# A change to a kernel

A Trainium2 kernel in raw Bass. Each change is traced through the code before it is run; then its result is given, and at the end why.

## The inputs

From the reference program:

~~~python
D_MODEL = 1024
BATCH = 1
SEQ = 1024
DEPTH = 2
GRID_W = 64
CTX_LEN = 256
N_MIXERS = 2
D_RNN = 1024
RG_HEADS = 8
RG_BLOCK = D_RNN // RG_HEADS
RG_CONV = 4
RG_C = 8.0
POOL_WINDOWS = (2, 4, 8, 16)
N_POOL_GROUPS = len(POOL_WINDOWS)
POOL_GROUP = D_MODEL // N_POOL_GROUPS
D_FF = 3 * D_MODEL
FFN_CONV = 3
N_MOD = 6
N_RG_LAYERS = (DEPTH + 1) // 2
N_POOL_LAYERS = DEPTH // 2
EPS = 1e-6
kernel_name = "hybrid_rglru_pool_dit_trunk"
_drawn_inputs = setup_inputs
def setup_inputs(seed: int = 0) -> dict:
    key = jax.random.key(seed)
    ks = iter(jax.random.split(key, 32))
    f32 = jnp.float32
    def nrm(shape, scale):
        return jax.random.normal(next(ks), shape, f32) * scale
    a0 = jax.random.uniform(next(ks), (N_RG_LAYERS, 2, D_RNN), f32, 0.9, 0.999)
    return {
        "x": nrm((BATCH, SEQ, D_MODEL), 1.0),
        "c": nrm((BATCH, D_MODEL), 1.0),
        "ctx": nrm((BATCH, CTX_LEN, D_MODEL), 1.0),
        "c_ctx": nrm((D_MODEL,), 1.0),
        "ada_w": nrm((DEPTH, D_MODEL, N_MOD * D_MODEL), 0.5 * D_MODEL ** -0.5),
        "ada_b": nrm((DEPTH, N_MOD * D_MODEL), 0.01),
        "norm_pre_mix": 1.0 + nrm((DEPTH, D_MODEL), 0.05),
        "norm_post_mix": 1.0 + nrm((DEPTH, D_MODEL), 0.05),
        "norm_pre_ffn": 1.0 + nrm((DEPTH, D_MODEL), 0.05),
        "norm_post_ffn": 1.0 + nrm((DEPTH, D_MODEL), 0.05),
        "rg_w_in": nrm((N_RG_LAYERS, D_MODEL, 2 * D_RNN), D_MODEL ** -0.5),
        "rg_conv_w": nrm((N_RG_LAYERS, RG_CONV, D_RNN), RG_CONV ** -0.5),
        "rg_conv_b": nrm((N_RG_LAYERS, D_RNN), 0.01),
        "rg_gate_a_w": nrm((N_RG_LAYERS, 2, RG_HEADS, RG_BLOCK, RG_BLOCK), RG_BLOCK ** -0.5),
        "rg_gate_a_b": nrm((N_RG_LAYERS, 2, D_RNN), 0.01),
        "rg_gate_x_w": nrm((N_RG_LAYERS, 2, RG_HEADS, RG_BLOCK, RG_BLOCK), RG_BLOCK ** -0.5),
        "rg_gate_x_b": nrm((N_RG_LAYERS, 2, D_RNN), 0.01),
        "rg_lambda": jnp.log(a0) - jnp.log1p(-a0),
        "rg_w_out": nrm((N_RG_LAYERS, D_RNN, D_MODEL), D_RNN ** -0.5),
        "pool_w": nrm((N_POOL_LAYERS, N_POOL_GROUPS, POOL_GROUP, POOL_GROUP), POOL_GROUP ** -0.5),
        "pool_b": nrm((N_POOL_LAYERS, D_MODEL), 0.01),
        "pool_scale": 1.0 + nrm((N_POOL_LAYERS, D_MODEL), 0.1),
        "ffn_w_up": nrm((DEPTH, D_MODEL, 2 * D_FF), D_MODEL ** -0.5),
        "ffn_conv_w": nrm((DEPTH, FFN_CONV, D_FF), FFN_CONV ** -0.5),
        "ffn_conv_b": nrm((DEPTH, D_FF), 0.01),
        "ffn_w_down": nrm((DEPTH, D_FF, D_MODEL), D_FF ** -0.5),
    }
def setup_inputs(seed=0):
    import zlib
    import numpy as np
    out = dict(_drawn_inputs(seed))
    spreads = {}
    factors = {'ctx': 4.244,
     'norm_post_mix': 2.679,
     'norm_post_ffn': 2.917,
     'rg_conv_b': 6.093,
     'rg_gate_a_b': 39.289,
     'rg_gate_x_b': 23.543,
     'pool_b': 8.0,
     'ffn_conv_b': 8.0}
    for name, (base, spread) in spreads.items():
        noise = np.random.default_rng([zlib.crc32(name.encode()), seed]).standard_normal(out[name].shape)
        drawn = base * np.exp(spread * noise) if base else spread * noise
        out[name] = __import__('jax').numpy.asarray(drawn.astype(out[name].dtype))
    for name, factor in factors.items():
        out[name] = (out[name] * factor).astype(out[name].dtype)
    return out
~~~

## The kernel

This version passes the check below. Parts that the changes do not touch are left out, as marked.

~~~python
from contextlib import ExitStack
import concourse.bass as bass
from concourse import mybir
P = 128
D = 1024
T = 1024
NC_ = 256
KT = D // P
HF = 512
NH = 8
FJ = 3 * D // P
GW = 64
# ... lines 13 to 38 left out
def build_trunk(nc, xT, ctxT, params, ada, wA, wB, wC, gatew, poolw, poolcnt, ident_in, outT):
    with ExitStack() as top:
# ... lines 41 to 57 left out
        raw = {"A": rawA, "B": sb("rawB", [P, D]), "C": rawC}
        W_hi = {s: sb(f"W{s}_hi", [P, D], F32R) for s in "ABC"}
        W_lo = {"A": sb("WA_lo", [P, D], F32R), "B": sb("WB_lo", [P, D], F32R), "C": WC_lo}
# ... lines 61 to 90 left out
        X, = overlay(64, ("X", [P, KT, T]))
# ... lines 92 to 128 left out
        def ready_at(name, t, first=False):
            return nth(READY_FIRST if first else READY_ORDER, name, t)
        def unit_at(s, L, j=0):
            return N_STD + (2 * L + j if s == "A" else L)
        def raw_at(s, L, j=0):
# ... lines 134 to 161 left out
        t_raw, t_hi, t_lo, t4_lo = sem("t_raw"), sem("t_hi"), sem("t_lo"), sem("t4_lo")
# ... lines 163 to 192 left out
        scan_ctx, scan_done, ysum_made, gy_made = sem("scan_ctx"), sem("scan_done"), sem("ysum_made"), sem("gy_made")
        u_evac, tap_done, conv_a, conv_done = sem("u_evac"), sem("tap_done"), sem("conv_a"), sem("conv_done")
        gelu_done, f_mul, f_hi, f_ready = sem("gelu_done"), sem("f_mul"), sem("f_hi"), sem("f_ready")
        d_done, d_added, d_copied = sem("d_done"), sem("d_added"), sem("d_copied")
        tile_affine, band_step, band_ready = sem("tile_affine"), sem("band_step"), sem("band_ready")
        cols_full, cols_made = sem("cnt_cols_full"), sem("cnt_cols_made")
        cols_step, cols_ready = sem("cnt_cols_step"), sem("cnt_cols_ready")
        z_done, zt_hi, zt_lo = sem("z_done"), sem("zt_hi"), sem("zt_lo")
        cdiag_step, pool_evac, pool_biased = sem("cnt_diag_made"), sem("pool_evac"), sem("pool_biased")
        last_mul, last_hi, last_ready = sem("last_f_mul"), sem("last_f_hi"), sem("last_f_ready")
        cnt_full = [sem(f"cnt_full{g}") for g in range(4)]
        poolw_full, pool_mm, out_done = sem("poolw_full"), sem("pool_mm"), sem("out_done")
        block = top.enter_context(nc.Block())
        def col(name, n=0, w=1):
            c = _COLS[name] + n
            return par[:, bass.ds(c, w)]
        def flat(banks):
            return banks.rearrange("p a b -> p (a b)")
        def hs(h):
            return slice(h * HF, h * HF + HF)
        H_BASE = {0: 0, 1: 16, 2: 32, 4: 48}
        GATED = [(h, k) for h in range(2) for k in range(KT - 1)] + [(0, KT - 1), (1, KT - 1)]
        LO_POOL = [(0, 0), (0, 1), (1, 0), (1, 1), (1, 2)]
        LO_DVE = [(0, k) for k in range(2, KT)] + [(1, k) for k in range(3, KT)]
        def gated_at(h, k):
            return H_BASE[1] + GATED.index((h, k)) + 1
        FILL = {0: 0, 1: 2, 3: 4}
        AFFINE_BASE = {0: 0, 1: 8, 3: 16}
        BOX_TILES = (6, 7, 4, 5, 2, 3, 0, 1) + tuple(range(KT))
        def cnt_diag(n):
            b = n % 6
            return (W_hi["C"][:], spare[:, 0:D], spare[:, D:2 * D])[b // 2][:, b % 2 * HF:b % 2 * HF + HF]
        def form(q, h):
            if (q, h) == (4, 0):
# ... lines 227 to 240 stand in the diff
        def odds_to(q, h):
            return adds_to(q, h, 0, 2)
        def both_to(q, h):
            return trees_to(q, h)
        def trees_to(q, h):
            return sum(form(n, h) == "tree" for n in range(q))
        def square_slot(q, h, p):
            if q in (1, 2):
                return (sq1, sq2)[q - 1][:, p], 0
            if q in (4, 6) and h == 0:
                return (sq4[:, p % 4] if q == 4 else sq6[:, p]), 0
            if q % 2 == 0 and q:
                return (acc + tuple(S))[p % 4], p // 4 * HF
            return acc[p] if p < 2 else S[p % 2], h * HF
        def square_cols(q, h, p):
            src, at = square_slot(q, h, p)
            return src[:, at:at + HF]
        def ssq_bank(q, h):
            return 2 if q in (3, 7) else 6 + h if q == 4 else 4 + h
        def rb_bank(q, h):
            return 3 if q in (3, 7) and h == 0 else 6 + h
        def wait_h(eng, fill, h, k):
            eng.wait_ge(h_ready[k % 2], 8 * (fill // 2) + 4 * h + k // 2 + 1)
        def wait_new(eng, i, h, m):
            eng.wait_ge(x_new[m % 2], 8 * i + 4 * h + m // 2 + 1)
        @block.sync
        def _(sp_):
            def load_raw(s, n):
                if not (isinstance(n, int) and n == 0):
                    sp_.wait_ge(w_ready[s], n)
                if s != "C" and isinstance(n, int) and n >= NH + REPEATED:
                    n -= REPEATED
                sp_.dma_start(raw[s][:], {"A": wA, "B": wB, "C": wC}[s][n]).then_inc(raw_full[s], 16)
# ... lines 274 to 331 left out
            for n in range(NH + 2, N_STD + 1):
                load_raw("A", n)
                load_raw("B", n)
                if n == NH + 4:
                    sp_.wait_ge(gy_made, NH)
                    for i in range(4):
                        load_x(i, X, res_full)
# ... lines 339 to 344 left out
            def save_x(i, h):
                for q in range(4):
                    wait_new(sp_, i, h, 2 * q)
                    wait_new(sp_, i, h, 2 * q + 1)
                    sp_.dma_start(outT[:, 2 * q:2 * q + 2, hs(h)], X[:, 2 * q:2 * q + 2, hs(h)])\
                       .then_inc(x_saved[q // 2], 16)
            def reload_x(L):
# ... lines 352 to 354 left out
                for h in range(2):
                    for q in range(4):
                        sp_.dma_start(X[:, 2 * q:2 * q + 2, hs(h)], outT[:, 2 * q:2 * q + 2, hs(h)])\
# ... lines 358 to 420 left out
            for h in range(2):
                for m in range(KT):
                    wait_new(sp_, 3, h, m)
                    sp_.dma_start(outT[:, m, hs(h)], X[:, m, hs(h)]).then_inc(out_done, 16)
            sp_.wait_ge(out_done, 16 * 2 * KT)
        @block.tensor
        def _(pe):
# ... lines 428 to 471 left out
            def square_sums(q, h):
                last, total = square_slot(q, h, KT - 1), square_slot(q, h, 0)
                kind = form(q, h)
                if kind == "chain":
                    end = chain_end(q, h)
                    if q % 2 == 0:
                        for p in range(end, KT):
                            pe.wait_ge(sq_made[h], 8 * q + p + 1)
                            column_sums(q, h, *square_slot(q, h, p), p == end, False)
                    pe.wait_ge(sum_even[h], evens_to(q + 1, h))
                    column_sums(q, h, *total, q == 1 or end == KT, q != 1 or end == KT)
                    if q == 1 and end < KT:
                        pe.wait_ge(sq_made[h], 8 * q + KT)
                        column_sums(q, h, *last, False, True)
                elif kind == "late":
                    for n in range(4):
                        if n < 2:
                            pe.wait_ge((sum_even, sum_odd)[n][h], (evens_to, odds_to)[n](q + 1, h))
                        else:
                            pe.wait_ge(sq_made[h], 8 * q + n + 5)
                        column_sums(q, h, *square_slot(q, h, n if n < 2 else n + 4), n == 0, n == 3)
                elif kind == "tree":
                    pe.wait_ge(sum_last[h], trees_to(q + 1, h))
                    column_sums(q, h, *total, True, True)
                else:
                    pe.wait_ge(acc_copied, 1)
                    column_sums(q, h, *total, True, True)
# ... lines 499 to 510 left out
            def norm(q, h):
                square_sums(q, h)
# ... lines 513 to 600 left out
            for m in range(KT):
# ... lines 602 to 604 left out
                for k in range(KT):
# ... lines 606 to 610 left out
                    if (m, k) == (1, 3):
                        square_sums(1, 0)
                    if (m, k) == (1, 7):
                        spread(1, 0)
                    if (m, k) == (5, 5):
                        square_sums(2, 0)
# ... lines 617 to 645 left out
            def down_last(L):
# ... lines 647 to 665 left out
                for n in range(6, 2 * KT):
# ... lines 667 to 673 left out
                    if n == 9:
                        square_sums(q, 0)
                    if n == 11:
                        spread(q, 0)
                square_sums(q, 1)
# ... lines 679 to 708 left out
                else:
                    pe.wait_ge(d_added, d_count(L, 8 * (c - 1)))
                if L == 0 and not first:
                    pe.wait_ge(ada_added, NH + j)
                    ada_columns(4 * NH + 2 * j - 2, 2, ps[:, 0, 0:2])
                quarter("S4", t, first)
                quarter("S1", t, first)
                pe.wait_ge(t1_made, t)
                quarter("S2", t, first)
                pe.wait_ge(up_added, added_at("u0", t))
                quarter("S3", t, first)
                pe.wait_ge(up_added, added_at("u2", t))
                quarter("22", t, first)
                if not last:
                    down(L, j - 1)
            def first_pair(L, h):
                a, b, c = ("A", AB01), ("B", AB45), ("C", AB23)
                joint = 6 if h else 0 if L == 0 else KT
                order = [(u, k) for k in range(joint) for u in (a, b)]
                order += [(u, k) for u in (a, b) for k in range(joint, KT)]
                order += [(c, k) for k in range(KT)]
                for (s, banks), k in order:
                    if k == 0 and s == "C":
                        pe.wait_ge(extra_ready, L + 2)
                        if L == 0:
                            pe.wait_ge(y_evac, 2 * KT)
                    elif k == 0:
                        pe.wait_ge(w_ready[s], unit_at(s, L) + 1)
                    wait_h(pe, 2 + 2 * L, h, k)
                    if (L, h, s) == (0, 0, "A"):
                        if k == 0:
                            pe.wait_ge(y_evac, KT + 5)
                        if k == 3:
# ... lines 742 to 748 stand in the diff
                        mm.then_inc(extra_done if s == "C" else unit_done[s], 1)
            def ffn(L):
                first_pair(L, 0)
                if L == 0:
                    pe.wait_ge(cols_full, 16)
                    pe.matmul(ps[:, 6, 8:8 + 4 * KT], cnt_row[0:4 * KT], ident[0:4 * KT, 0:4 * KT],
                              start=True, stop=True).then_inc(cols_made, 1)
                    ada_columns(4 * NH + 2, 2, ps[:, 6, 0:2])
                norm(2 + 4 * L, 1)
                first_pair(L, 1)
                pe.wait_ge(w_ready["A"], unit_at("A", L, 1) + 1)
                if L == 0:
                    pe.wait_ge(ada_added, NH + 2)
                for k in range(KT):
                    mm = product("A", k * P, [piece(AB67, H_hi, H_lo, k, h) for h in range(2)], k == 0, k == KT - 1)
                mm.then_inc(unit_done["A"], 1)
                if L == 0:
                    pe.wait_ge(u_evac, 2)
                    ada_direct(ps[:, 3, 0:2])
                down(L, 0)
                ffn_step(L, 2)
                with pe.Fori(3, FJ - 1) as j:
                    ffn_step(L, j)
                ffn_step(L, FJ - 1)
                down_last(L)
            ffn(0)
            add_squares(4, 0, range(2, KT))
            norm(4, 0)
            def z_tile(i, hook=False):
                b = 2 * (i % 3)
                if i == 0:
                    pe.wait_ge(poolw_full, 16)
                if i >= 3:
                    pe.wait_ge(zt_lo, i - 2)
# ... lines 783 to 800 left out
                if n >= 4:
                    pe.wait_ge(pool_evac, n - 3)
                if n % 2 == 0:
                    pe.wait_ge(cdiag_step, n // 2 + 1)
                own = range(4 * h, 4 * h + 4)
                def less_count(z, i, **flags):
                    c = (i - 4 * h) * P
                    return pe.matmul(out[:, c:c + P], z[:, i, mt * P:mt * P + P], cnt_diag(n // 2)[:, c:c + P],
                                     **flags)
                for i in own:
                    less_count(ZT_hi, i, start=i == 4 * h, stop=False)
                for i in range(KT):
                    first = 2 * i - w // 2 + 1
                    r0, r1 = max(first, 8 * h), min(first + w + 1, 8 * h + 8)
                    if r0 >= r1:
                        continue
                    at = BAND_AT[g] + (r0 - first) * GW
                    for z in (ZT_hi, ZT_lo):
                        pe.matmul(out[:, (r0 - 8 * h) * GW:(r1 - 8 * h) * GW], z[:, i, mt * P:mt * P + P],
                                  band[:, at:at + (r1 - r0) * GW], start=False, stop=False)
                for i in own:
                    mm = less_count(ZT_lo, i, start=False, stop=i == own[-1])
                mm.then_inc(pool_mm, 1)
            for i in range(3):
                z_tile(i)
            square_sums(4, 1)
            z_tile(3, hook=True)
            for i in range(4, KT):
                z_tile(i)
            for n in range(2 * KT):
                window_sums(n)
                if n == 9:
                    square_sums(5, 0)
                if n == 10:
# ... lines 835 to 841 stand in the diff
            A = act.activation
            def round_hi(s, n):
                act.wait_ge(raw_full[s], 16 * n + 16)
                if not (isinstance(n, int) and n == 0):
                    act.wait_ge(unit_done[s], n)
                A(W_hi[s][:], raw[s][:], ACT.Copy).then_inc(w_hi[s], 1)
            def round_down(L, j):
                n = DN * L + j
                act.wait_ge(raw_full["C"], 16 * n + 16)
                if not (isinstance(n, int) and n == 0):
                    act.wait_ge(d_done, 8 * (FJ * L + j))
                A(W_hi["C"][:], raw["C"][:], ACT.Copy).then_inc(w_hi["C"], 1)
            def round_op(name, L, j):
                t = step_at(L, j)
                dst, _, at = OPS[name]
                if name in ("S1", "S2", "S4"):
                    act.wait_ge(made, made_at(name, t))
                    src, src_at = So_raw, at
                else:
                    s = "A" if name[0] == "1" else "B"
                    src, src_at = raw[s], at
                    act.wait_ge(raw_full[s], 16 * raw_at(s, L, j) + 16)
                    if name == "S3":
                        act.wait_ge(made, made_at("S3", t))
                    if isinstance(j, int) and j == 2:
                        act.wait_ge(unit_done[s], unit_at(s, L, 1) + 1)
                    else:
                        act.wait_ge(op_done, done_at(name, t - 1))
                A(dst[:, at:at + HF], src[:, src_at:src_at + HF], ACT.Copy).then_inc(op_hi, 1)
            def square(q, h, p, src, scale=1.0, bias=0.0):
                if q in (1, 2):
                    if h == 1 and p == 0:
                        act.wait_ge(ssq_done[0], q + 1)
                elif q in (4, 6):
# ... lines 876 to 889 left out
            def fill_h(i, L, ffn_part, h, ks=range(KT)):
                for k in ks:
# ... lines 892 to 1010 left out
            def squares_x(q, i, h, ms):
                for m in ms:
                    wait_new(act, i, h, m)
                    square(q, h, m, X[:, m, hs(h)])
            def fill_ffn(L, h, ks=range(KT)):
                act.wait_ge(coef_ready, 2 + 2 * L)
                fill_h(1 + 2 * L, L, 1, h, ks)
            for m in range(KT):
# ... lines 1019 to 1022 left out
                if m == 5:
                    fill_ffn(0, 0, (0, 1))
                if m == 6:
                    fill_ffn(0, 0, (4, 5))
# ... lines 1027 to 1029 left out
                if m == KT - 1:
                    fill_ffn(0, 0, (6, 7))
# ... lines 1032 to 1040 left out
                if m == 5:
                    fill_ffn(0, 0, (2, 3))
# ... lines 1043 to 1046 left out
            fill_ffn(0, 1)
            def round_t(L, n):
                for k in range(KT // 2):
                    act.wait_ge(t_raw, 16 * L + (0, 8, 4, 12)[n] + k + 1)
# ... lines 1051 to 1056 left out
                A(S[0][:], S[0][:], ACT.Gelu_apprx_tanh).then_inc(gelu_done, 1)
            def copy_p1(t):
                act.wait_ge(op_done, done_at("11", t))
                if isinstance(t, int) and t % UP == 1:
                    act.wait_ge(t4_lo, 4 * (t // UP) + 4)
                if not (isinstance(t, int) and t == 1):
                    act.wait_ge(up_added, added_at("u2", t - 1))
                A(t1[:], ps[:, OUT["11"]], ACT.Copy).then_inc(t1_made, 1)
            def copy_u(L, j, banks):
                if j:
                    act.wait_ge(extra_done, L + 1)
                else:
                    act.wait_ge(unit_done["A"], unit_at("A", L) + 1)
                if FJ * L + j:
                    act.wait_ge(conv_done, FJ * L + j)
                A(Ub[:, 1:T + 1], flat(banks), ACT.Copy).then_inc(u_evac, 1)
                act.wait_ge(u_evac, 2 * L + j + 1)
                if j:
                    act.wait_ge(f_mul, DN * L + j)
                tap(L, j)
            def round_f(L, j):
                act.wait_ge(f_mul, DN * L + j + 1)
                A(F_hi[:], S[1][:], ACT.Copy).then_inc(f_hi, 1)
            def ffn_first(L):
                round_second(L)
                copy_u(L, 0, AB01)
                round_t(L, 0)
                gelu(L, 0)
                round_t(L, 2)
                round_f(L, 0)
                round_down(L, 0)
                copy_u(L, 1, AB23)
                round_t(L, 1)
                if L == 0:
# ... lines 1091 to 1102 stand in the diff
                gelu(L, 1)
                copy_down(L, 7)
                act.wait_ge(unit_done["A"], unit_at("A", L, 1) + 1)
                round_t(L, 3)
                for name in ("S3", "22"):
                    round_op(name, L, 2)
            def copy_down(L, m):
                act.wait_ge(d_done, 8 * FJ * L + m + 1)
                A(Y[:, m], flat((AB01, AB45, AB23)[m % 3]), ACT.Copy).then_inc(d_copied, 1)
            def ffn_step(L, j):
                t = step_at(L, j)
                static = isinstance(j, int)
                last = static and j == FJ - 1
                round_f(L, j - 1)
                copy_p1(t)
                round_down(L, j - 1)
                if not last:
                    round_op("11", L, j + 1)
                    round_op("12", L, j + 1)
                    round_op("S1", L, j + 1)
                else:
                    act.wait_ge(last_full, 16 * L + 16)
                    act.wait_ge(op_done, done_at("12", t))
                    A(W_hi["A"][:], raw["B"][:], ACT.Copy).then_inc(lastw_hi, 1)
                act.wait_ge(up_added, added_at("u1", t))
                act.wait_ge(f_mul, DN * L + j)
                tap(L, j)
                if not last:
                    round_op("S2", L, j + 1)
                    round_op("S4", L, j + 1)
                    round_op("S3", L, j + 1)
                    round_op("22", L, j + 1)
                gelu(L, j)
                if not last:
# ... lines 1137 to 1162 left out
            def z_hi(i):
                act.wait_ge(z_done, i + 1)
                A(ZT_hi[:, i], flat((AB01, AB23, AB45)[i % 3]), ACT.Copy).then_inc(zt_hi, 1)
            squares_x(4, 1, 0, (0, 1))
            norm_root(3, 1)
            squares_x(4, 1, 0, range(2, KT))
            act.wait_ge(acc_done, KT)
            A(square_cols(4, 0, 0), ps[:, 5], ACT.Copy).then_inc(acc_copied, 1)
            norm_root(4, 0)
            act.wait_ge(coef_ready, 4)
            squares_x(4, 1, 1, (0, 1))
            affine(0)
            squares_x(4, 1, 1, (2, 3))
            z_hi(0)
            squares_x(4, 1, 1, range(4, KT))
            z_hi(1)
            z_hi(2)
            norm_root(4, 1)
            affine(1)
            for i in range(3, KT):
                z_hi(i)
            act.wait_ge(d_done, 8 * FJ)
            for s in "AB":
                act.wait_ge(raw_full[s], 16 * raw_at(s, 1) + 16)
                A(W_hi[s][:], raw[s][:], ACT.Copy).then_inc(w_hi[s], 1)
            for n in range(2 * KT):
                h, mt = n // KT, BOX_TILES[n]
                act.wait_ge(pool_evac, n + 1)
                square(5, h, n % KT, Y[:, mt, hs(h)], col("pool_scale", mt), pbs[:, mt:mt + 1])
                A(Y[:, mt, hs(h)], Y[:, mt, hs(h)], ACT.Identity, scale=col("pool_scale", mt),
                  bias=pbs[:, mt:mt + 1]).then_inc(pool_biased, 1)
                if n == 9:
                    norm_root(5, 0)
                if n in (12, 13):
                    squares_x(6, 2, 0, ((0, 1), range(2, KT))[n - 12])
            norm_root(6, 0)
            round_extra(1)
            norm_root(5, 1)
            fill_ffn(1, 0)
            squares_x(6, 2, 1, range(KT))
            norm_root(6, 1)
            fill_ffn(1, 1)
            ffn(1)
        @block.gpsimd
        def _(pool):
            TT = pool.tensor_tensor
            def lo_of_unit(s, n):
                pool.wait_ge(w_hi[s], n + 1)
                TT(W_lo[s][:], raw[s][:], W_hi[s][:].bitcast(F32), ALU.subtract).then_inc(w_ready[s], 1)
            def lo_of_extra(L):
                pool.wait_ge(extra_hi, L + 2)
                TT(W_lo["C"][:], raw["C"][:], W_hi["C"][:].bitcast(F32), ALU.subtract).then_inc(extra_ready, 1)
            def lo_of_odd(i, h, ks=range(1, KT, 2)):
                for k in ks:
                    pool.wait_ge(h_hi, H_BASE[FILL[i]] + 8 * h + k + 1)
                    TT(H_lo[:, k, hs(h)], Y[:, k, hs(h)], H_hi[:, k, hs(h)].bitcast(F32), ALU.subtract)\
                        .then_inc(h_ready[1], 1)
            def odd_sum(q, h, p):
                pool.wait_ge(sq_made[h], 8 * q + p + 1)
                if p > 3:
                    pool.wait_ge(sum_odd[h], odds_to(q, h) + p // 2 - 1)
                to = square_cols(q, h, 1)
                TT(to, to, square_cols(q, h, p), ALU.add).then_inc(sum_odd[h], 1)
            def odd_sums(q, h):
                for p in (3, 5):
                    odd_sum(q, h, p)
            def ada_product(e):
                if isinstance(e, int) and e == 1:
                    pool.wait_ge(e1_full, 16)
                    dst = E_first
                else:
                    pool.wait_ge(e_full, 16 if isinstance(e, int) and e == 0 else 16 * (e - 1))
                    dst = E
                TT(dst[:], dst[:], silu_c[:, :, 0:1].to_broadcast([P, KT, P]), ALU.mult).then_inc(e_mul, 1)
            def add_odd(i, h, ms):
                for m in ms:
# ... lines 1239 to 1243 left out
                    TT(X[:, m, hs(h)], X[:, m, hs(h)], Y[:, m, hs(h)], ALU.add).then_inc(x_new[1], 1)
# ... lines 1245 to 1259 left out
            def fill_ffn(L, h):
                if h == 1 - L:
                    pool.wait_ge(ssq_done[1], 2)
                    pool.memset(Ub[:, 0:1], 0.0)
                    pool.memset(Ub[:, T + 1:T + 2], 0.0)
                lo_of_odd(1 + 2 * L, h)
# ... lines 1266 to 1328 left out
            fill_ffn(0, 1)
# ... lines 1330 to 1434 left out
            fill_ffn(1, 0)
            add_odd(2, 1, (1, 3, 5, 7))
            fill_ffn(1, 1)
            ffn(1)
        @block.vector
        def _(dve):
            TT, STT, TS = dve.tensor_tensor, dve.scalar_tensor_tensor, dve.tensor_scalar
            def even_sum(q, h, p):
                dve.wait_ge(sq_made[h], 8 * q + p + 1)
                if p > 2:
                    dve.wait_ge(sum_even[h], evens_to(q, h) + p // 2 - 1)
                to = square_cols(q, h, 0)
                TT(to, to, square_cols(q, h, p), ALU.add).then_inc(sum_even[h], 1)
            def merge_sums(q, h):
                total, odd = square_cols(q, h, 0), square_cols(q, h, 1)
                dve.wait_ge(sum_even[h], evens_to(q, h) + 3)
                dve.wait_ge(sum_odd[h], odds_to(q, h) + 2)
                TT(total, total, odd, ALU.add).then_inc(sum_both[h], 1)
            def last_sum(q, h):
                total = square_cols(q, h, 0)
                dve.wait_ge(sum_both[h], both_to(q, h) + 1)
                dve.wait_ge(sq_made[h], 8 * q + 8)
                TT(total, total, square_cols(q, h, KT - 1), ALU.add).then_inc(sum_last[h], 1)
            def chain_sums(q, h, ps_):
                for p in ps_:
                    dve.wait_ge(sq_made[h], 8 * q + p + 1)
                    if p > 1:
                        dve.wait_ge(sum_even[h], evens_to(q, h) + p - 1)
                    to = square_cols(q, h, 0)
                    TT(to, to, square_cols(q, h, p), ALU.add).then_inc(sum_even[h], 1)
            def even_sums(q, h):
                for p in range(2, KT, 2):
                    even_sum(q, h, p)
                merge_sums(q, h)
                last_sum(q, h)
# ... lines 1470 to 1475 left out
            def ada_sum(p, i):
# ... lines 1477 to 1480 left out
                dve.tensor_reduce(red[:, i], src[:].rearrange("p k m -> p m k"), mybir.AxisListType.X, ALU.add)\
# ... lines 1482 to 1510 left out
            def scale_tiles(i, q, h, src, fill=True, ks=range(KT)):
                dve.wait_ge(rb_done[h], q + 1)
                for k in ks:
                    STT(Y[:, k, hs(h)], src[:, k, hs(h)], cA[:, i, k:k + 1], ps[:, rb_bank(q, h)],
                        ALU.mult, ALU.mult).then_inc(x_scaled, 1)
                    if fill and k % 2:
                        e = k - 1
                        c = {0: 0, 1: 24, 3: 72}[i] + e
                        dve.wait_ge(h_hi, H_BASE[FILL[i]] + 8 * h + e + 1)
                        STT(H_lo[:, e, hs(h)], Y[:, e, hs(h)], M[:, c:c + 1], H_hi[:, e, hs(h)].bitcast(F32),
                            ALU.add, ALU.subtract).then_inc(h_ready[0], 1)
            def gate_tiles(i, q, h, ms):
                dve.wait_ge(rb_done[h], q + 1)
                for m in ms:
                    STT(Y[:, m, hs(h)], Y[:, m, hs(h)], cG[:, i, m:m + 1], ps[:, rb_bank(q, h)],
                        ALU.mult, ALU.mult).then_inc(y_scaled, 1)
                    if m % 2:
# ... lines 1528 to 1532 left out
                        TT(X[:, m - 1, hs(h)], X[:, m - 1, hs(h)], Y[:, m - 1, hs(h)], ALU.add)\
# ... lines 1534 to 1596 left out
            scale_tiles(0, 0, 0, Y)
            scale_tiles(0, 0, 1, Y)
# ... lines 1599 to 1661 left out
            chain_sums(1, 0, range(1, KT))
# ... lines 1663 to 1669 left out
            chain_sums(2, 0, range(1, KT))
            chain_sums(1, 1, range(1, 4))
            norm_scale(2, 0)
            chain_sums(1, 1, (4,))
            scale_tiles(1, 2, 0, X, ks=range(6))
            chain_sums(1, 1, (5, 6))
            scale_tiles(1, 2, 0, X, ks=(6, 7))
# ... lines 1677 to 1682 left out
            chain_sums(2, 1, range(1, chain_end(2, 1)))
            norm_scale(2, 1)
            scale_tiles(1, 2, 1, X)
# ... lines 1686 to 1703 left out
            def add_down_last(L):
                i, q = 1 + 2 * L, 3 + 4 * L
                for n in range(2 * KT):
# ... lines 1707 to 1714 left out
                    if n in (3, 5, 7):
                        even_sum(q, 0, n - 1)
                    if n == 7:
                        merge_sums(q, 0)
                    if n == 8:
                        last_sum(q, 0)
                    if n in (11, 13):
                        even_sum(q, 1, n - 9)
# ... lines 1723 to 1729 left out
                    norm_scale(4, 0)
            def right_raws(L):
                i, a, half = 1 + 2 * L, 48 * L + 24, KT // 2
                dve.wait_ge(x_scaled, 16 * i + 16)
                dve.wait_ge(affine_made, AFFINE_BASE[i] + 8)
                def minus(out, x, y):
                    return TT(out, x, y, ALU.subtract)
                for k in range(half):
                    minus(T_raw[0][k], Y[:, k, hs(1)], Y[:, k, hs(0)]).then_inc(t_raw, 1)
                dve.wait_ge(x_saved[1], 64 * (L + 1))
                for k in range(half):
                    if k == 2:
                        taps(L, 0)
                    if k % 2:
                        minus(T_raw[2][k], Y[:, k + half, hs(1)], Y[:, k, hs(1)]).then_inc(t_raw, 1)
                    else:
                        STT(T_raw[2][k], Y[:, k + half, hs(1)], dM[:, k:k + 1], Y[:, k, hs(1)],
                            ALU.add, ALU.subtract).then_inc(t_raw, 1)
                gated(L, 0)
                dve.wait_ge(x_saved[0], 64 * (L + 1))
                for k in range(half):
                    dve.wait_ge(t_raw, 16 * L + half + k + 1)
                    if k % 2:
                        TT(T_raw[1][k], T_raw[2][k], Y[:, k, hs(0)], ALU.add).then_inc(t_raw, 1)
                    else:
                        STT(T_raw[1][k], Y[:, k, hs(0)], M[:, a + k:a + k + 1], T_raw[2][k],
                            ALU.add, ALU.add).then_inc(t_raw, 1)
                for k in range(half):
                    dve.wait_ge(t_raw, 16 * L + 2 * half + k + 1)
                    if k % 2:
                        minus(T_raw[3][k], T_raw[1][k], Y[:, k + half, hs(0)]).then_inc(t_raw, 1)
                    else:
                        c = a + k + half
# ... lines 1763 to 1770 stand in the diff
            def conv_left(L, j):
                c = FJ * L + j
                dve.wait_ge(tap_done, c + 1)
                STT(S[0][:], Ub[:, 0:T], col("ffn_conv_w", 72 * L + j), S[0][:], ALU.mult, ALU.add)\
                    .then_inc(conv_a, 1)
            def conv_right(L, j):
                c = FJ * L + j
                dve.wait_ge(conv_a, c + 1)
                STT(S[0][:], Ub[:, 2:T + 2], col("ffn_conv_w", 72 * L + 48 + j), S[0][:], ALU.mult, ALU.add)\
                    .then_inc(conv_done, 1)
            def taps(L, j):
                conv_left(L, j)
                conv_right(L, j)
            def gated(L, j):
                dve.wait_ge(gelu_done, FJ * L + j + 1)
                if isinstance(j, int) and j < 2:
                    if j:
                        dve.wait_ge(unit_done["A"], unit_at("A", L, 1) + 1)
                        dve.wait_ge(d_done, 8 * (FJ * L + j))
                    else:
                        dve.wait_ge(unit_done["B"], unit_at("B", L) + 1)
                    TT(S[1][:], S[0][:], flat(AB67 if j else AB45), ALU.mult).then_inc(f_mul, 1)
                else:
                    dve.wait_ge(d_done, 8 * (FJ * L + j))
                    dve.wait_ge(up_added, added_at("v0", step_at(L, j)))
                    TT(S[1][:], S[0][:], V[:], ALU.mult).then_inc(f_mul, 1)
            def ffn_first(L):
                if L == 0:
                    dve.wait_ge(cols_made, 1)
                    dve.wait_ge(ada_out, NH + 2)
                    dve.reciprocal(cc[:, 1], ps[:, 6, 8:8 + 4 * KT]).then_inc(cols_step, 1)
                    add_ada_bias(ps[:, 6, 0:2], 48, 2, NH + 2)
                right_raws(L)
                if L == 0:
# ... lines 1805 to 1811 stand in the diff
                static = isinstance(j, int)
                first, last = static and j == 2, static and j == FJ - 1
                p = {name: ps[:, OUT[name]] for name in OPS}
                u_0, u_1 = Ub[:, 1:HF + 1], Ub[:, HF + 1:T + 1]
                if not first:
# ... lines 1817 to 1823 stand in the diff
                if L == 0:
                    if not first:
                        add_ada_bias(ps[:, 0, 0:2], 46 + 2 * j, 2, NH + 1 + j)
                    ada_sum(j, 0)
                dve.wait_ge(op_done, done_at("S2", t))
                TT(U2[:], t1[:], p["S2"], ALU.add).then_inc(up_added, 1)
                dve.wait_ge(up_added, added_at("u2", t))
                dve.wait_ge(op_done, done_at("S1", t))
                TT(u_1, U2[:], p["S1"], ALU.add).then_inc(up_added, 1)
                dve.wait_ge(up_added, added_at("u1_part", t))
                dve.wait_ge(op_done, done_at("S4", t))
                TT(u_1, u_1, p["S4"], ALU.add).then_inc(up_added, 1)
                dve.wait_ge(op_done, done_at("S3", t))
                TT(U2[:], U2[:], p["S3"], ALU.add).then_inc(up_added, 1)
                dve.wait_ge(up_added, added_at("u3", t))
                TT(V[:, hs(1)], U2[:], p["S1"], ALU.add).then_inc(up_added, 1)
                conv_left(L, j)
                dve.wait_ge(op_done, done_at("22", t))
                TT(V[:, hs(0)], U2[:], p["22"], ALU.subtract).then_inc(up_added, 1)
                if not last:
                    add_down(L, j - 1)
                    return
                conv_right(L, j)
                dve.wait_ge(gelu_done, FJ * (L + 1))
                dve.wait_ge(up_added, added_at("v0", t))
                dve.wait_ge(f_ready, DN * (L + 1))
                for h in range(2):
                    TT(S[1][:, hs(h)], S[0][:, hs(h)], V[:, hs(h)], ALU.mult).then_inc(last_mul, 1)
                for h in range(2):
                    dve.wait_ge(last_hi, 2 * L + h + 1)
                    TT(W_lo["B"][:, hs(h)], S[1][:, hs(h)], W_hi["B"][:, hs(h)].bitcast(F32),
                       ALU.subtract).then_inc(last_ready, 1)
            def ffn(L):
                ffn_first(L)
# ... lines 1858 to 1863 left out
            def z_lo(i):
                dve.wait_ge(zt_hi, i + 1)
                TT(ZT_lo[:, i], flat((AB01, AB23, AB45)[i % 3]), ZT_hi[:, i].bitcast(F32), ALU.subtract)\
                    .then_inc(zt_lo, 1)
            scale_tiles(2, 4, 0, X, False)
            gate_tiles(1, 3, 1, (6, 7))
            chain_sums(4, 1, range(1, chain_end(4, 1)))
            for i in range(3):
                z_lo(i)
            norm_scale(4, 1)
            scale_tiles(2, 4, 1, X, False)
            for i in range(3, KT):
                z_lo(i)
            for n in range(2 * KT):
                h, mt = n // KT, BOX_TILES[n]
                if n < KT and n % 2 == 0:
                    dve.wait_ge(cnt_full[mt // 2], 16)
                dve.wait_ge(pool_mm, n + 1)
                TT(Y[:, mt, hs(h)], ps[:, n % 4], cnt[mt // 2][:, hs(h)], ALU.mult).then_inc(pool_evac, 1)
                if n in (4, 6, 8):
                    even_sum(5, 0, n - 2)
                if n == 8:
                    merge_sums(5, 0)
                    last_sum(5, 0)
                if n == 10:
                    norm_scale(5, 0)
                if n in (11, 13):
                    even_sum(5, 1, n - 9)
                if n == 11:
                    dve.wait_ge(pool_biased, KT)
                    gate_tiles(2, 5, 0, (0, 1))
                if n == 12:
                    gate_tiles(2, 5, 0, range(2, 6))
                if n == 13:
# ... lines 1898 to 1911 stand in the diff
            norm_scale(6, 1)
            scale_tiles(3, 6, 1, X)
            ffn(1)
            gate_tiles(3, 7, 1, range(KT))
def kernel(**inputs):
    import numpy as np
    import concourse.bacc as bacc
    from concourse.bass_utils import run_bass_kernel_spmd as run
    a = {k: np.asarray(v) for k, v in inputs.items()}
    def channel_major(x):
        return np.ascontiguousarray(x.reshape(x.shape[0], -1, P).transpose(2, 1, 0))
    def columns(v):
        return v.reshape(-1, P).T
    def out_tiles(w):
        return w.reshape(KT, P, -1, P).transpose(2, 1, 0, 3).reshape(-1, P, D)
    par = np.concatenate([columns(a[n]) for n in (
        "ada_b", "norm_pre_mix", "norm_post_mix", "norm_pre_ffn", "norm_post_ffn", "rg_conv_w", "rg_conv_b",
        "rg_gate_a_b", "rg_gate_x_b", "rg_lambda", "pool_b", "pool_scale", "ffn_conv_w", "ffn_conv_b")]
        + [np.stack([columns(a["c"]), columns(a["c_ctx"])], axis=-1).reshape(P, 16)], axis=1)
    w_in, w_out = out_tiles(a["rg_w_in"][0]), out_tiles(a["rg_w_out"][0])
    up = [out_tiles(a["ffn_w_up"][i]) for i in range(2)]
    down = a["ffn_w_down"].reshape(2 * FJ, P, D)
    pool = a["pool_w"][0].reshape(2, 2, 2, P, 256).transpose(0, 3, 1, 2, 4).reshape(2, P, D)
    slot_a = np.concatenate([w_in[NH:], w_out[0::2], up[0][:FJ], up[1][:FJ]])
    slot_b = np.concatenate([w_in[:NH], w_out[1::2], up[0][FJ:], up[1][FJ:]])
    gw = np.stack([a["rg_gate_a_w"][0], a["rg_gate_x_w"][0]], axis=1)
    gw = gw.transpose(2, 3, 0, 1, 4).reshape(NH, P, 4, P)
    ada = np.concatenate([out_tiles(a["ada_w"][i]) for i in range(2)])
    def reach(n, w):
        t = np.arange(n)
        return np.clip(t + w // 2, 0, n) - np.clip(t - w // 2, 0, n)
    cnt = np.stack([(1.0 / np.outer(reach(GR, w), reach(GW, w))).reshape(T) for w in WINDOWS]).astype(np.float32)
    arrays = {
        "xT": channel_major(a["x"][0]), "ctxT": channel_major(a["ctx"][0]), "params": par, "ada": ada,
# ... lines 1946 to 1955 left out
~~~

## The check

Each version is built for the chip and then run in the instruction-level simulator with its race detector on. The run must end, and the outputs must be finite and agree with the reference within bounds. A version can fail by a data race, a semaphore race, a deadlock, NaN or inf, wrong values, a read of memory that it has not written, or a refusal by the build. The simulator fills memory that was never written with NaN and refuses most reads of bytes that still belong to an earlier tile. The race detector takes semaphore waits and drains, with what follows from them, as order. Queue order serves between TensorE's matmuls and transposes, except in the row-tile case below; on another engine it does not order a compute instruction's write after an earlier compute instruction's read, whatever the distance. It also counts as data races, when nothing orders them, two engines on one PSUM bank and 32-partition quadrant, reads included; two matmuls from different row tiles of one tiling mode into one bank and quadrant; and two Pool instructions in which different Q7 cores both read or both write the same 16 partitions, the cores being counted from each operand's start partition. A wait on an engine's compute instruction covers its earlier compute instructions. Most reads of SBUF or PSUM bytes last written under another tensor's name are refused, padding included.

## Change 1, to the kernel above

~~~diff
--- before.py
+++ after.py
@@ -227,14 +227,16 @@
                 return "acc"
             if q == 1 or q and q % 2 == 0:
                 return "chain"
-            return "late" if q in (3, 7) and h else "tree"
+            return "late" if q and h else "tree"
         def adds_to(q, h, chain, pairs, tree=0):
             each = {"chain": chain, "tree": pairs + tree, "late": pairs, "acc": 0}
             return sum(each[form(n, h)] for n in range(q))
         def chain_end(q, h):
             if (q, h) == (1, 1):
                 return KT - 1
-            return KT - 2 if h and q % 2 == 0 or q == 6 else KT
+            if (q, h) == (6, 0):
+                return KT - 3
+            return KT - 2 if h and q % 2 == 0 else KT
         def evens_to(q, h):
             each = {"tree": 3, "late": 2, "acc": 0}
             return sum(chain_end(n, h) - 1 if form(n, h) == "chain" else each[form(n, h)] for n in range(q))
@@ -742,7 +744,9 @@
                             square_sums(1, 1)
                         if k == 7:
                             spread(1, 1)
-                    if (L, h, s, k) == (1, 0, "A", 2):
+                    if (L, h, s, k) == (1, 0, "A", 1):
+                        square_sums(5, 1)
+                    if (L, h, s, k) == (1, 0, "A", 4):
                         spread(5, 1)
                     mm = product(s, k * P, [piece(banks, H_hi, H_lo, k, h)], k == 0, k == KT - 1)
                     if h == 1 and k == KT - 1:
@@ -835,7 +839,6 @@
                     spread(5, 0)
             square_sums(6, 0)
             spread(6, 0)
-            square_sums(5, 1)
             ffn(1)
         @block.scalar
         def _(act):
@@ -1091,12 +1094,14 @@
                     act.wait_ge(ada_out, NH + 3)
                 for name in ("S4", "S1"):
                     round_op(name, L, 2)
-                act.wait_ge(t_raw, 16 * (L + 1))
+                act.wait_ge(t_raw, 16 * L + 12)
                 copy_down(L, 0)
                 copy_down(L, 1)
                 for name in ("11", "12"):
                     round_op(name, L, 2)
                 for m in range(2, 6):
+                    if m == 4:
+                        act.wait_ge(t_raw, 16 * (L + 1))
                     copy_down(L, m)
                 round_op("S2", L, 2)
                 copy_down(L, 6)
@@ -1763,8 +1768,8 @@
                         STT(T_raw[3][k], T_raw[1][k], M[:, c:c + 1], Y[:, k + half, hs(0)],
                             ALU.subtract, ALU.subtract).then_inc(t_raw, 1)
                 dve.wait_ge(t_raw, 16 * L + 4 * half)
-            def right_lo(L, n):
-                for k in range(KT // 2):
+            def right_lo(L, n, ks=range(KT // 2)):
+                for k in ks:
                     dve.wait_ge(t_hi, 16 * L + (0, 8, 4, 12)[n] + k + 1)
                     TT(T_lo[n][:, k], T_raw[n][k], T_hi[n][:, k].bitcast(F32), ALU.subtract)\
                         .then_inc(t_lo, 1)
@@ -1805,7 +1810,9 @@
                     add_ada_bias(ps[:, 3, 0:2], 50, 2, NH + 3)
                 right_lo(L, 0)
                 taps(L, 1)
-                right_lo(L, 1)
+                right_lo(L, 1, (0, 1))
+                gated(L, 1)
+                right_lo(L, 1, (2, 3))
                 right_lo(L, 2)
             def ffn_step(L, j):
                 t = step_at(L, j)
@@ -1817,7 +1824,8 @@
                     conv_right(L, j - 1)
                 if L == 0 and not first:
                     ada_sum(j - 1, 1)
-                gated(L, j - 1)
+                if not first:
+                    gated(L, j - 1)
                 dve.wait_ge(op_done, done_at("12", t))
                 dve.wait_ge(t1_made, t)
                 TT(u_0, t1[:], p["12"], ALU.add).then_inc(up_added, 1)
@@ -1898,14 +1906,11 @@
                     gate_tiles(2, 5, 0, (6, 7))
                 if n == 14:
                     chain_sums(6, 0, (1, 2))
-            chain_sums(6, 0, (3, 4, 5))
+            chain_sums(6, 0, (3, 4))
             norm_scale(6, 0)
-            even_sum(5, 1, 6)
-            merge_sums(5, 1)
-            last_sum(5, 1)
-            scale_tiles(3, 6, 0, X, ks=range(2))
+            scale_tiles(3, 6, 0, X, ks=range(6))
             norm_scale(5, 1)
-            scale_tiles(3, 6, 0, X, ks=range(2, KT))
+            scale_tiles(3, 6, 0, X, ks=(6, 7))
             dve.wait_ge(pool_biased, 2 * KT)
             gate_tiles(2, 5, 1, range(KT))
             chain_sums(6, 1, range(1, chain_end(6, 1)))
~~~

### Trace

1. Hunks in diff order.
 - `form`: "late" becomes `q and h`. `chain_end(6, 0)` goes from 6 to 5. This touches counts on `sum_even`, `sum_both`, `sum_last`.
 - `first_pair`: for (1, 0, "A"), `square_sums(5, 1)` enters at k = 1, and `spread(5, 1)` moves from k = 2 to k = 4. Banks 5 and 7, `ssq_done[1]`.
 - PE tail: `square_sums(5, 1)` before `ffn(1)` is removed.
 - ACT `ffn_first`: the `t_raw` wait before `copy_down(L, 0)` drops from 16(L+1) to 16L+12, and the full wait moves to m == 4. Buffer Y.
 - `right_lo` gains `ks`. DVE `ffn_first` splits `right_lo(L, 1)` around a new `gated(L, 1)`, and `ffn_step` skips it when `first`. Buffers S[1], T_lo.
 - DVE tail: `chain_sums(6, 0)` ends at p = 4. The last even, merge and last sums of (5, 1) go. `scale_tiles(3, 6, 0)` runs six tiles before `norm_scale(5, 1)`.

2. Which forms change? Chains are q = 1, 2, 4, 6 apart from (4, 0), which is "acc". Of the rest, q = 0 is falsy and stays "tree" on both halves, while (3, 1) and (7, 1) were already "late". Only (5, 1) moves. Late needs two even and two odd adds. DVE keeps `even_sum(5, 1, n - 9)` at n = 11, 13, so p = 2, 4, matching `each = {"tree": 3, "late": 2, ...}`. `odds_to` gives 2 for tree and late alike, so that count does not move. PE then sums slots 0, 1, 6, 7, with `sq_made[1]` waits at 8*5+7 and 8*5+8. Nothing printed on half 1 waits for `sum_both` or `sum_last` after q = 5, since (7, 1) is late. The counts agree.

3. Does chain (6, 0) still cover all eight squares? DVE adds p = 1, 2 at n == 14, then 3, 4, which is four increments. `evens_to(7, 0) - evens_to(6, 0)` is `chain_end - 1` = 4. PE sums p = 5, 6, 7 with `p == end` as start, then the total with stop. This closes.

4. Bank of the moved sums: `ssq_bank(5, 1)` is 4 + 1 = 5. In `first_pair(1, 0)` the pieces use half 0 of AB01, AB45 and AB23, taken by the halves' layout as banks 0, 4 and 2. Bank 5 is next used by `norm(6, 1)`, whose squares are made on ACT after `norm_root(5, 1)`. No clash appears.

5. Now the order of the moved call. With L = 1, h = 0, `joint` is KT, so `order` starts (A, 0), (B, 0), (A, 1). At every entry `wait_h(pe, 2 + 2 * L, h, k)` comes before the hook. For (A, 0) it is fill 4, k = 0: `h_ready[0]` ≥ 8*2 + 0 + 0 + 1 = 17. For (A, 1) it is `h_ready[1]` ≥ 17. Only then does PE reach `square_sums(5, 1)`. Who supplies increment 17 of `h_ready[0]`?

6. Fill 0 gives 8 increments per parity and fill 2 eight more, so 17 is the first of fill 4. Its producer is DVE `scale_tiles(3, 6, 0, X, ks=range(6))` at k = 1, e = 0: `dve.wait_ge(h_hi, H_BASE[FILL[i]] + 8 * h + e + 1)`, that is 48 + 0 + 0 + 1 = 49. The odd side on Pool, `lo_of_odd(3, 0)`, waits for `h_hi` ≥ 50. Fill 4 is made by ACT in `fill_ffn(1, 0)`, which calls `fill_h(3, 1, 1, 0)`.

7. Where does ACT stand? The printed ACT tail, which no hunk touches, reads `norm_root(6, 0)`, `round_extra(1)`, `norm_root(5, 1)`, `fill_ffn(1, 0)`. The body of `norm_root` is left out. Its job is the root of the sums that `square_sums(5, 1)` leaves in bank 5, so it has to wait for PE's `ssq_done[1]` at 6, in the form `square` prints as `act.wait_ge(ssq_done[0], q + 1)`. The Trainium skill's PSUM page describes the ScalarE queue as strict FIFO, so `fill_ffn(1, 0)` cannot pass a blocked `norm_root(5, 1)`.

8. Follow the cycle. ACT in `norm_root(5, 1)` waits for PE `square_sums(5, 1)`. PE waits at (A, 0) for `h_ready[0]` ≥ 17. DVE waits at k = 1 for `h_hi` ≥ 49. ACT raises 49 only in `fill_ffn(1, 0)`, after `norm_root(5, 1)`. Could another path break it? Before the change `square_sums(5, 1)` stood ahead of `ffn(1)` and thus ahead of `wait_h`; that call is deleted, and the only remaining one is behind the wait. Even with the hook placed before the k = 1 wait, (A, 0) alone would hold PE. No timing avoids it.

9. DVE shows a second closed path. `norm_scale(5, 1)` now follows six tiles, of which k = 1, 3, 5 wait on `h_hi` 49, 51 and 53. DVE's later work therefore cannot release ACT either.

10. `copy_down` early: t_raw 16L+12 covers T_raw[0], [2] and [1], the last readers of Y[:, 0..3]. T_raw[3] reads `Y[:, k + half, hs(0)]`, so only tiles 4 to 7, and the full wait stands at m == 4. This closes.

11. `gated(L, 1)` early: it waits for `gelu_done`, `unit_done["A"]` and `d_done` ≥ 8(FJ*L+1). ACT reaches `gelu(L, 1)` after `taps(L, 1)`, which DVE has already issued, and after `round_t(L, 1)`, whose raws precede in `right_raws`. PE's `down(L, 0)` does not stand behind it in the printed lines. S[1] is overwritten only after `d_done` covers step 0. No fault is found, though the Pool parts are left out.

12. Weighing: counts, banks and the Y reuse hold. The moved `square_sums(5, 1)` forms a wait cycle among PE, ACT and DVE at the start of layer 1's FFN, certain on every schedule. One unseen link is the wait inside `norm_root`, which its role requires. The forecast is a deadlock.

Verdict before the run: it deadlocks (chance of passing: 3 in 100).

### Result

The version deadlocked.

~~~text
DeadlockException: Deadlock detected!
simulate(): machine quiescent with 31 timeline(s) still parked — deadlock:
  core 0 I-3016: parked on SemWait { wait: SyncWait { sync_type: semaphore, id: 193, ant_name: Some("h_ready_even"), wait_mode: sem_ge_imm, wait_value: Some(17), wait_reg: None }, receive_overhead_ns: 29 }
  core 0 I-323: parked on SemWait { wait: SyncWait { sync_type: semaphore, id: 203, ant_name: Some("x_new_even"), wait_mode: sem_ge_imm, wait_value: Some(21), wait_reg: None }, receive_overhead_ns: 0 }
  core 0 I-4980: parked on SemWait { wait: SyncWait { sync_type: semaphore, id: 173, ant_name: Some("ssq_done1"), wait_mode: sem_ge_imm, wait_value: Some(6), wait_reg: None }, receive_overhead_ns: 8 }
  core 0 I-5808: parked on SemWait { wait: SyncWait { sync_type: semaphore, id: 192, ant_name: Some("h_hi"), wait_mode: sem_ge_imm, wait_value: Some(50), wait_reg: None }, receive_overhead_ns: 35 }
[cut]
~~~

## Why change 1 failed

Another version passed the same check. Against the failing version:

~~~diff
--- before.py
+++ after.py
@@ -1202,8 +1202,9 @@
                     squares_x(6, 2, 0, ((0, 1), range(2, KT))[n - 12])
             norm_root(6, 0)
             round_extra(1)
+            fill_ffn(1, 0, (0, 1))
             norm_root(5, 1)
-            fill_ffn(1, 0)
+            fill_ffn(1, 0, range(2, KT))
             squares_x(6, 2, 1, range(KT))
             norm_root(6, 1)
             fill_ffn(1, 1)
~~~

The message pins two sides. PE is parked on `h_ready_even` ≥ 17: in `first_pair(1, 0)`, `wait_h(pe, 2 + 2 * L, h, k)` gives 8·2 + 0 + 0 + 1 = 17 at the first (A, 0). ACT is parked on `ssq_done1` ≥ 6, which only `square_sums(5, 1)` supplies; the change deleted the call before `ffn(1)` and left it behind that wait, at k = 1.

Increment 17 comes from DVE's `scale_tiles(3, 6, 0, X, ks=range(6))` at k = 1, after `h_hi` ≥ 49. ACT raises 49 in `fill_ffn(1, 0)`, queued after `norm_root(5, 1)`, which holds the `ssq_done1` wait. The `h_hi` ≥ 50 wait is likely Pool's `lo_of_odd(3, 0)`. The cycle closes on every schedule. In the passing kernel, `square_sums(5, 1)` stood ahead of any `wait_h` of that fill.

The repair's `fill_ffn(1, 0, (0, 1))` before `norm_root(5, 1)` raises `h_hi` to 50. DVE and Pool then give both parities their 17, PE reaches (A, 1) and runs `square_sums(5, 1)`, and ACT proceeds to `range(2, KT)`. This cures the cycle.

The rule is in the code: each queue waits in order for an increment issued behind another blocked queue. A chip would hang too, since the Trainium skill's debugging page lists unsatisfiable semaphore waits as a cause of hangs and its PSUM page calls ScalarE's queue strict FIFO.

The trace in hindsight. Step 9 is false in calling the DVE order a second closed path: the passing version keeps the six tiles ahead of `norm_scale(5, 1)`, with `h_hi` 51 and 53 raised only after `norm_root(5, 1)`, and it runs to the end, so `norm_root(5, 1)` does not wait for that `norm_scale`. Steps 5 to 8 decided it: 8·2 + 1 = 17 for `h_ready[0]`, 48 + 1 = 49 for `h_hi`, and `ssq_done[1]` at 6; the message shows 17 and 6, and 50 for the odd fill as step 6 counted. Step 7 inferred the wait inside the left-out `norm_root`; the `ssq_done1` entry now settles it. The DVE side at 49 is not among the printed entries and rests on the code. Steps 10 and 11, on the early `copy_down` and `gated(L, 1)`, concerned lines that the passing version keeps, so its pass settles them for the checker; step 4's bank layout rested on left-out definitions.

To carry over. When a producer call is moved behind a wait on its own queue, trace the increment that wait needs back through the other engines' program order, and see whether any of them is queued behind a consumer of the moved call.
